# A change to a kernel

A Trainium2 kernel in raw Bass. Each change is traced through the code before it is run; then its result is given, and at the end why.

## The inputs

From the reference program:

~~~python
D_MODEL = 1024
BATCH = 1
SEQ = 1024
DEPTH = 1
DEC_BATCH = 8
DEC_SEQ = 8
PAST_LEN = 8192
PAGE_SIZE = 128
POOL_WINDOWS = (2, 4, 8, 16)
POOL_GROUPS = len(POOL_WINDOWS)
POOL_GROUP_DIM = D_MODEL // 8
POOL_WIDTH = POOL_GROUPS * POOL_GROUP_DIM
POOL_HIST = max(POOL_WINDOWS) - 1
ML_HEADS = 4
ML_WIDTH = D_MODEL
ML_HEAD_DIM = ML_WIDTH // ML_HEADS
ML_CHUNK = 64
M_INIT = -1e30
D_FF = ((8 * D_MODEL + 3 * 256 - 1) // (3 * 256)) * 256
EPS = 1e-6
IN_WIDTHS = (POOL_WIDTH, ML_WIDTH, ML_WIDTH, ML_WIDTH, ML_WIDTH, ML_HEADS, ML_HEADS, D_MODEL, D_MODEL)
N_IN = sum(IN_WIDTHS)
IN_SPLITS = tuple(sum(IN_WIDTHS[:i + 1]) for i in range(len(IN_WIDTHS) - 1))
kernel_name = "hybrid_pool_mlstm_adaln_decode_step"
_drawn_inputs = setup_inputs
def setup_inputs(seed: int = 0) -> dict:
    key = jax.random.key(seed)
    ks = jax.random.split(key, 32)
    nrm = lambda i, shape, s=1.0: jax.random.normal(ks[i], shape, jnp.float32) * s
    D, H, DK = D_MODEL, ML_HEADS, ML_HEAD_DIM
    return {
        "x_prompt": nrm(0, (BATCH, SEQ, D)),
        "x_sample": nrm(1, (DEC_BATCH, DEC_SEQ, D)),
        "c_prompt": nrm(2, (BATCH, D)),
        "c_sample": nrm(3, (DEC_BATCH, D)),
        "state_pool": nrm(4, (DEPTH, DEC_BATCH, POOL_HIST, POOL_WIDTH)),
        "state_mlstm_c": nrm(5, (DEPTH, DEC_BATCH, H, DK, DK), 0.5),
        "state_mlstm_n": nrm(6, (DEPTH, DEC_BATCH, H, DK), 0.5),
        "state_mlstm_m": nrm(7, (DEPTH, DEC_BATCH, H)),
        "g_mix": 1.0 + nrm(8, (DEPTH, D), 0.02),
        "g_ffn": 1.0 + nrm(9, (DEPTH, D), 0.02),
        "g_final": 1.0 + nrm(10, (D,), 0.02),
        "w_ada": nrm(11, (DEPTH, D, 6 * D), 0.5 * D ** -0.5),
        "b_ada": nrm(12, (DEPTH, 6 * D), 0.02),
        "w_in": nrm(13, (DEPTH, D, N_IN), D ** -0.5),
        "b_igate": nrm(14, (DEPTH, H), 0.1),
        "b_fgate": jnp.linspace(3.0, 6.0, H, dtype=jnp.float32)[None, :] + nrm(15, (DEPTH, H), 0.1),
        "w_pool": nrm(16, (DEPTH, POOL_GROUPS, POOL_GROUP_DIM, POOL_GROUP_DIM), POOL_GROUP_DIM ** -0.5),
        "s_pool": 0.5 + nrm(17, (DEPTH, POOL_WIDTH), 0.1),
        "g_head": 1.0 + nrm(18, (DEPTH, ML_WIDTH), 0.02),
        "w_branch_pool": nrm(19, (DEPTH, POOL_WIDTH, D), POOL_WIDTH ** -0.5),
        "w_branch_mlstm": nrm(20, (DEPTH, ML_WIDTH, D), ML_WIDTH ** -0.5),
        "w_out": nrm(21, (DEPTH, D, D), D ** -0.5),
        "w_gate_up": nrm(22, (DEPTH, D, 2 * D_FF), D ** -0.5),
        "w_down": nrm(23, (DEPTH, D_FF, D), D_FF ** -0.5),
    }
def setup_inputs(seed=0):
    import zlib
    import numpy as np
    out = dict(_drawn_inputs(seed))
    spreads = {}
    factors = {'g_ffn': 8.0, 'g_final': 8.604, 's_pool': 3.757, 'g_head': 27.84}
    for name, (base, spread) in spreads.items():
        noise = np.random.default_rng([zlib.crc32(name.encode()), seed]).standard_normal(out[name].shape)
        drawn = base * np.exp(spread * noise) if base else spread * noise
        out[name] = __import__('jax').numpy.asarray(drawn.astype(out[name].dtype))
    for name, factor in factors.items():
        out[name] = (out[name] * factor).astype(out[name].dtype)
    return out
~~~

## The kernel

This version passes the check below. Parts that the changes do not touch are left out, as marked.

~~~python
from contextlib import ExitStack
import concourse.bass as bass
from concourse import mybir
F32 = mybir.dt.float32
F32R = mybir.dt.float32r
ALU = mybir.AluOpType
ACT = mybir.ActivationFunctionType
ds = bass.ds
P = 128
D = 1024
KT = D // P
SEQ = 1024
NB, NT = 8, 8
SMP = NB * NT
T = SEQ + SMP
TT = 9
CH = ((0, 384), (384, 768), (768, T))
GRP = 1 + NB
PW = 512
PG = PW // P
HIST = 15
H = 4
# ... lines 23 to 33 left out
NA = 6 * KT
V_MIX, V_FFN, V_FIN, V_HEAD, V_POOL, V_ADA = 0, 8, 16, 24, 32, 36
NV = V_ADA + NA
SH1, SC1, GT1, SH2, SC2, GT2 = (KT * j for j in range(6))
Z_U, Z_Q, Z_K, Z_V, Z_O, Z_GP, Z_GM, Z_X, Z_D = 0, 4, 12, 20, 28, 36, 44, 52, 60
GATE_COL = PW + 4 * D
# ... lines 40 to 48 stand in the diff
R_COLS = R_L1 + 14
R_L2 = R_L1 + 32
RPC = 23
R_UT = R_L2 + NCK * RPC
# ... lines 53 to 59 stand in the diff
    if n < U_BM:
        return T_BP + 2 * (n - U_BP) + 1
# ... lines 62 to 68 left out
def trunk(nc, x_prompt, x_sample, c_prompt, c_sample, state_pool, state_c, state_n, state_m,
# ... lines 70 to 75 left out
    negg_dram = nc.dram_tensor("negg_rows", (HC, CK), F32).ap()
    tab_s_dram = nc.dram_tensor("tab_s", (5, HC, NT), F32).ap()
    decay_dram = nc.dram_tensor("decay_rows", (2, HC), F32).ap()
    top = ExitStack()
    with top:
        top.enter_context(nc.allow_non_contiguous_dma(reason="single columns of gates, stabilisers and normalisers"))
        def sem(name):
            return top.enter_context(nc.semaphore(name))
        def sb(stack, name, shape, dt=F32):
            return stack.enter_context(nc.sbuf_tensor(name, shape, dt))
        ident = sb(top, "ident", [P, P])
        ones = sb(top, "ones", [P, P])
        vec = sb(top, "vec", [P, NV])
        mod = sb(top, "mod", [P, NA, GRP])
        amp1 = sb(top, "amp1", [P, KT, GRP])
        amp2 = sb(top, "amp2", [P, KT, GRP])
        epsc = sb(top, "epsc", [P, 1])
# ... lines 93 to 96 left out
        act_lo = sb(top, "act_lo", [P, KT, T], F32R)
        stage = sb(top, "stage", [P, 2, T])
        dec = sb(top, "dec", [P, 2, HC])
        colp = sb(top, "colp", [P, 4, HC])
        scol = sb(top, "scol", [SMP, 4, H])
# ... lines 102 to 113 stand in the diff
        hrow = sb(early, "hrow", [NB * HIST, PW])
# ... lines 115 to 120 stand in the diff
        win = sb(mixer, "win", [P, 2, HIST + SEQ])
        mixer.close()
        gtab = ExitStack()
        sb(gtab, "over_xtok", [P, TT * D])
        gates = sb(gtab, "gates", [8, T])
# ... lines 126 to 134 left out
        hmT = sb(top, "hmT", [P, KT, T])
# ... lines 136 to 177 left out
        sq = sb(top, "sq", [P, T])
        ssq = sb(top, "ssq", [P, T])
# ... lines 180 to 184 left out
        dT = sb(brn, "dT", [P, 2, T])
        brn.close()
        ffn = ExitStack()
        a_hi = sb(ffn, "a_hi", [P, 2, T], F32R)
        a_lo = sb(ffn, "a_lo", [P, 2, T], F32R)
# ... lines 190 to 196 stand in the diff
        misc = top.enter_context(nc.psum_tensor("misc", [P, 2, 512], F32))
# ... lines 198 to 213 stand in the diff
        lnterm_ready, cummax_ready, mprow_ready = sem("lnterm_ready"), sem("cummax_ready"), sem("mprow_ready")
        g_ready, gexp_ready, tables_ready = sem("g_ready"), sem("gexp_ready"), sem("tables_ready")
        tables_out, tables_in = sem("tables_out"), sem("tables_in")
        ext_in, d_out = sem("ext_in"), sem("d_out")
        qkv_in, mls_init, chunk_prep = pair("qkv_in"), sem("mls_init"), sem("chunk_prep")
        weights_exp, inter_ready = sem("weights_exp"), sem("inter_ready")
        msq_ready, hstd_ready, hf_ready = sem("msq_ready"), sem("hstd_ready"), sem("hf_ready")
        outs = sem("outs")
        head_in, cs_out = pair("head_in"), pair("cs_out")
        vs_init, head_prep, head_keys, head_kb = sem("vs_init"), sem("head_prep"), sem("head_keys"), sem("head_kb")
        pe_passed, pool_passed = sem("pe_passed"), sem("pool_passed")
        n_ready, nO_ready = sem("n_ready"), sem("nO_ready")
        d_in = pair("d_in")
        yphi_ready = sem("yphi_ready")
        gin_in, oin_in = pair("gin_in"), pair("oin_in")
# ... lines 229 to 239 stand in the diff
            return k % 2, k // 2 + i * (per // 2)
        def wait_full(eng, sems, k, i=0, per=0, inc=1):
            slot, n = turn(k, i, per)
            eng.wait_ge(sems[slot], n * inc + inc)
# ... lines 244 to 247 left out
        def tile(k, c, lo=0, hi=None):
            return dense[:, 3 * (k % 2) + c, lo:CH[c][1] - CH[c][0] if hi is None else hi]
        def tile_wide(k):
            return dense[:, 3 * (k % 2):3 * (k % 2) + 2, 0:384]
        def wide(ap):
            return ap[:, 0:768].rearrange("p (c t) -> p c t", c=2)
        def bank(r, n=512, rows=P):
            return misc[0:rows, r % 2, 0:n]
# ... lines 256 to 258 left out
            return ap.unsqueeze(2).to_broadcast([P, NB, NT])
        def row(ap3, k):
# ... lines 261 to 266 stand in the diff
            def w_cols(w, col, n=P):
                return w[:, ds(col, n)].rearrange("(k p) n -> p k n", p=P)
            def load(n, src, i=0, per=0, kt=KT):
                wait_free(sp, raw_free, n, i, per)
                sp.dma_start(raw[:, n % 2, :].rearrange("p (k n) -> p k n", k=kt), src).then_inc(raw_in[n % 2], 16)
            def ada_load(a, i=0, per=0):
                wait_free(sp, ada_free, a, i, per)
                sp.dma_start(ada_w[:, a % 2, :, :], w_cols(w_ada[0], i * (256 * per) + 256 * a, 256)
# ... lines 275 to 293 stand in the diff
            sp.wait_ge(gates_out, 32)
            for n, h0 in (("ig", 0), ("fg", H)):
                sp.dma_start(tab[n][:, 0:CK], gate_rows_p[h0:h0 + H].rearrange("h (c t) -> (h c) t", t=CK)
                             ).then_inc(gates_in, 16)
                sp.dma_start(tab[n][:, CK:GL], gate_rows_s[h0:h0 + H].rearrange("h (c t) -> (h c) t", t=NT)
                             ).then_inc(gates_in, 16)
# ... lines 300 to 308 stand in the diff
            for j, n in enumerate(("r", "winter", "emt", "wend16", "negg")):
                sp.dma_start(tab_s_dram[j], tab[n][:, CK:GL]).then_inc(tables_out, 16)
            for j, col in enumerate((CK - 1, GL - 1)):
                sp.dma_start(decay_dram[j].rearrange("(r o) -> r o", o=1), tab["winter"][:, col:col + 1]
# ... lines 313 to 319 left out
            sp.dma_start(negg_s[:, :, :].rearrange("p h t -> p (h t)"),
                         tab_s_dram[4].rearrange("r t -> (r t)").partition_broadcast(SMP)).then_inc(tables_in, 16)
            for q in range(4):
                for h in range(H):
                    sp.dma_start(scol[:, q, h:h + 1],
# ... lines 325 to 332 stand in the diff
                col = PW + 3 * D + g * D + (2 * H if g else 0) + P * (j % 2)
                load(U_L2 + j, w_cols(w_in[0], i * 256 + col), i, per)
            def chunk_load(c, ci):
                sp.dma_start(qkv[:, c, :, :], z[Z_Q:Z_O, :, ds(ci * CK, CK)].rearrange("j p t -> p j t")
                             ).then_inc(qkv_in[c], 16)
                src = negg_dram.rearrange("(h c) t -> c h t", h=H)[ds(ci, 1)].rearrange("o h t -> (o h) t")
                sp.dma_start(neggb[:, c, :, :], src.partition_broadcast(P)).then_inc(qkv_in[c], 16)
            for j in range(2):
                l2_load(j)
            sp.wait_ge(x_spilled, 16)
# ... lines 343 to 446 left out
            for tt in range(TT):
                sp.wait_ge(ytok_act, tt + 1)
                sp.wait_ge(ytok_dve, tt + 1)
                dst = y_prompt[0, tt * P:(tt + 1) * P] if tt < 8 else y_sample.rearrange("b t d -> (b t) d")
# ... lines 451 to 454 left out
        def _(pool):
            step = [0]
            def link(ins):
                step[0] += 1
                ins.then_inc(pool_step, 1)
                pool.wait_ge(pool_step, step[0])
            pool.memset(ones[:, :], 1.0).then_inc(consts_ready, 1)
            pool.memset(epsc[:, :], EPS).then_inc(consts_ready, 1)
# ... lines 463 to 468 stand in the diff
            for g in range(PG):
# ... lines 470 to 473 left out
            for s in range(2):
                pool.wait_ge(stage_out[s], 2 * 16)
            for g in range(PG):
                pool.dma_start(ext_p[:, g, HIST:HIST + SEQ], z[Z_U + g, :, 0:SEQ]).then_inc(ext_in, 16)
                pool.dma_start(ext_s[:, g, :, HIST:HIST + NT], smp3(z[Z_U + g, :, SEQ:T])).then_inc(ext_in, 16)
            pool.wait_ge(ext_in, 2 * PG * 16)
            wait_full(pool, round_free, R_COLS + 1)
            for g in range(PG):
                for smp_part in (False, True):
# ... lines 483 to 488 left out
                    src, span, turn_ = ext, 1, 0
                    while span < 2 << g:
                        dst, turn_ = bufs[turn_], 1 - turn_
                        link(pool.tensor_tensor(cut(dst, 2 * span - 1, n), cut(src, 2 * span - 1, n),
                                                cut(src, span - 1, n - span), ALU.add))
                        src, span = dst, 2 * span
                    dst = bufs[turn_]
# ... lines 496 to 540 left out
            with pool.Fori(0, H // 2) as i:
                for s in range(2):
# ... lines 543 to 549 left out
                    pool.sem_inc(pool_passed, 1)
# ... lines 551 to 557 left out
                    pool.sem_inc(pool_passed, 1)
# ... lines 559 to 564 stand in the diff
                kw_ = {} if bias is None else {"bias": bias}
                act.activation(wide(dst), tile_wide(k), func, scale=scale, **kw_)
                return act.activation(dst[:, 768:T], tile(k, 2), func, scale=scale, **kw_)
            def split_hi(n, i=0, per=0):
                wait_full(act, raw_in, n, i, per, inc=16)
                act.activation(w_hi[:, n % 2, :], raw[:, n % 2, :], ACT.Copy).then_inc(hi_ready, 1)
            def modulation(r, m, a=None, i=0, per=0, mdyn=None):
                wait_full(act, round_full, r, i, per)
                if a is not None:
                    act.sem_inc(ada_free[a % 2], 1)
                if mdyn is None:
                    out, b = mod[:, m, :], vec[:, V_ADA + m:V_ADA + m + 1]
# ... lines 577 to 614 stand in the diff
            act.activation(wide(gates[:, :]), dense[0:8, s:s + 2, 0:384], ACT.Identity, bias=gbias[:, 0:1]
                           ).then_inc(gates_ready, 1)
            act.activation(gates[:, 768:T], dense[0:8, s + 2, 0:320], ACT.Identity, bias=gbias[:, 0:1]
                           ).then_inc(gates_ready, 1)
            act.wait_ge(gates_ready, 2)
            act.sem_inc(tile_free[T_GATE % 2], 1)
            split_hi(2)
            def evac(k, part, i=0, per=0):
                if part == 0:
                    wait_full(act, tile_full, k, i, per)
# ... lines 625 to 677 left out
            def chunk_act(c, i, slot):
# ... lines 679 to 685 left out
                if slot in (0, 1):
                    r = rb + 1 + slot
                    wait_full(act, round_full, r, i, 2 * RPC)
                    for a in range(2):
                        h = 2 * slot + a
                        ins = act.activation(kw[:, h, :], bank(r)[:, HD * a:HD * a + HD], ACT.Copy,
                                             scale=cur[:, c, 3, h:h + 1])
# ... lines 693 to 757 left out
            with act.Fori(0, 4) as i:
                for j in range(2):
                    k = T_BM + j
                    wait_full(act, gin_in, 8 + j, i, 2, 16)
                    act.activation(stage[:, k % 2, :], stage[:, k % 2, :], ACT.Sigmoid).then_inc(gsig_ready, 1)
                    wait_full(act, tile_full, k, i, 2)
                    split_hi(U_BM + 2 + j, i, 2)
            for k in range(KT):
                act.wait_ge(m32_ready, k + 1)
                act.activation(act_hi[:, k, :], hmT[:, k, :], ACT.Copy).then_inc(mhi_ready, 1)
            with act.Fori(0, 4) as i:
# ... lines 769 to 776 stand in the diff
            def silu(k, f, i, per=12):
                wait_full(act, tile_full, k, i, per)
                act.wait_ge(a32_ready, i * 2 + (f + 1))
                copy2(k, sil[:, :], ACT.Silu).then_inc(sil_ready, 1)
            def ffn_act(i, last=False):
# ... lines 782 to 796 left out
                for j in (4, 5):
                    wait_full(act, tile_full, last_tile(n + j), i, 12)
# ... lines 799 to 804 left out
            for k in range(KT):
                act.wait_ge(x2_ready, KT * (FI - 1) + k + 1)
# ... lines 807 to 817 stand in the diff
                if tt >= 2:
                    act.wait_ge(y_out[tt % 2], 16 * (tt // 2))
                act.activation(ytok[0:rows, tt % 2, 0:512], dense[0:rows, 3 * (k % 2), :], ACT.Copy,
                               scale=rcol[0:rows, tt:tt + 1]).then_inc(ytok_act, 1)
        @block.vector
        def _(dve):
# ... lines 824 to 826 left out
            def link(ins):
                steps[0] += 1
                ins.then_inc(dve_step, 1)
                dve.wait_ge(dve_step, now())
# ... lines 831 to 847 left out
            def low_rows(k, src, hi_sem, out_sem):
                dve.wait_ge(hi_sem, k + 1)
                dve.tensor_tensor(act_lo[:, k, :], src, act_hi[:, k, :].bitcast(F32), ALU.subtract).then_inc(out_sem, 1)
# ... lines 851 to 881 stand in the diff
            low_rows(KT - 1, h32[:, (KT - 1) % 2, :], hhi_ready, h_ready)
# ... lines 883 to 906 left out
            for h in range(H):
                c = slice(h * NCK, (h + 1) * NCK)
                link(dve.tensor_tensor_scan(mnext[:, c], rows2[:, 1, c], rows2[:, 0, c], NEG, ALU.max, ALU.add))
            dve.tensor_copy(mprow[:, :].rearrange("p (h c) -> p h c", h=H)[:, :, 1:NCK],
                            mnext[:, :].rearrange("p (h c) -> p h c", h=H)[:, :, 0:NCK - 1]).then_inc(mprow_ready, 1)
# ... lines 912 to 918 stand in the diff
            link(dve.tensor_scalar(tab["negg"][:, :], tab["g"][:, :], -1.0, None, ALU.mult))
            for a, cols in enumerate(parts):
                link(dve.tensor_copy(ngend[:, a:a + 1], tab["negg"][:, cols.stop - 1:cols.stop]))
            dve.tensor_tensor(tab["mt"][:, :], tab["b"][:, :], tab["g"][:, :], ALU.add).then_inc(g_ready, 1)
# ... lines 923 to 925 left out
            wait_full(dve, round_full, R_COLS)
# ... lines 927 to 1082 left out
            with dve.Fori(0, 4) as i:
                enter(i, 6)
                for j in range(2):
# ... lines 1086 to 1096 left out
                    dve.tensor_tensor(x1[:, SEQ:T], gsm[:, 0, :], xin[:, SEQ:T], ALU.add).then_inc(tile_free[k % 2], 1)
                    wait_full(dve, tile_free, k, i, 2)
                    link(dve.tensor_tensor(sq[:, :], x1, x1, ALU.mult))
                    link(dve.tensor_tensor(ssq[:, :], ssq[:, :], sq[:, :], ALU.add))
                    split_lo(U_OUT + 2 + j, i, 2)
                leave(4, 6)
            dve.sem_inc(xsum_ready, 1)
# ... lines 1104 to 1116 stand in the diff
            low_rows(KT - 1, h32[:, (KT - 1) % 2, :], h2hi_ready, h2_ready)
            dve.wait_ge(h2_ready, KT)
            def silu_taken(k, m):
                dve.wait_ge(sil_ready, m)
                dve.sem_inc(tile_free[k % 2], 1)
            def ffn_dve(i, last=False):
# ... lines 1123 to 1140 left out
                for o in range(KT):
# ... lines 1142 to 1150 left out
                    dve.tensor_tensor(smp3(g), smp3(tile(t, 2, 256, 320)), per_batch(gt[:, 1:GRP]), ALU.mult
                                      ).then_inc(tile_free[t % 2], 1)
                    wait_full(dve, tile_free, t, i, 12)
                    dve.tensor_tensor(x1[:, SEQ:T], g, x1[:, SEQ:T], ALU.add).then_inc(x2_ready, 1)
                    if o % 4 == 3 and not last:
                        split_lo(n + 6 + o // 4, i, 6)
            silu_taken(T_FFN, 1)
            split_lo(U_FFN + 2)
# ... lines 1159 to 1178 stand in the diff
                if tt >= 2:
                    dve.wait_ge(y_out[tt % 2], 16 * (tt // 2))
                dve.tensor_scalar(ytok[0:rows, tt % 2, 512:1024], dense[0:rows, 3 * (k % 2) + 1, :],
                                  rcol[0:rows, tt:tt + 1], None, ALU.mult).then_inc(ytok_dve, 1)
        @block.tensor
        def _(pe):
# ... lines 1185 to 1196 left out
            def take(r, i=0, per=0):
                wait_free(pe, round_free, r, i, per)
            def give(ins, r):
                ins.then_inc(round_full[r % 2], 1)
# ... lines 1201 to 1207 left out
            def two_units(n, k, ready):
                for j in range(2):
                    halves(n + j)
                    free_tile(k + j)
                for kk in range(KT):
# ... lines 1213 to 1228 stand in the diff
                for j in range(TT):
                    rows = P if j < 8 else SMP
                    c = j // 3
                    ins = pe.transpose(tile(k, c, P * (j - 3 * c), P * (j - 3 * c) + rows),
                                       xtok[0:rows, j, P * k:P * k + P], ident[0:rows, 0:rows])
                ins.then_inc(tile_full[k % 2], 1)
            def sum_partitions(k, src):
                free_tile(k)
# ... lines 1237 to 1244 stand in the diff
                take(r, i, per)
                for kk in range(KT):
# ... lines 1247 to 1256 stand in the diff
                rb = R_SEG[part]
                def body(i, per):
# ... lines 1259 to 1285 left out
            rows = NB * HIST
# ... lines 1287 to 1416 left out
            with pe.Fori(1, 4) as i:
# ... lines 1418 to 1424 stand in the diff
                for j in range(1 if first else 0, ups):
                    unit(n + j, k + j, i, 6, tper=12)
                wait_full(pe, tile_free, k + 2, i, 12)
# ... lines 1428 to 1436 left out
            with pe.Fori(1, FI - 1) as i:
# ... lines 1438 to 1449 stand in the diff
                if tt < 2:
                    free_tile(k)
                else:
                    pe.wait_ge(ytok_act, tt - 1)
                    pe.wait_ge(ytok_dve, tt - 1)
# ... lines 1455 to 1457 left out
                ins.then_inc(tile_full[k % 2], 1)
# ... lines 1459 to 1475 left out
    for i, shape in enumerate(_OUTS):
# ... lines 1477 to 1480 left out
~~~

## The check

Each version is built for the chip and then run in the instruction-level simulator with its race detector on. The run must end, and the outputs must be finite and agree with the reference within bounds. A version can fail by a data race, a semaphore race, a deadlock, NaN or inf, wrong values, a read of memory that it has not written, or a refusal by the build. The simulator fills memory that was never written with NaN and refuses most reads of bytes that still belong to an earlier tile. The race detector takes semaphore waits and drains, with what follows from them, as order. Queue order serves between TensorE's matmuls and transposes, except in the row-tile case below; on another engine it does not order a compute instruction's write after an earlier compute instruction's read, whatever the distance. It also counts as data races, when nothing orders them, two engines on one PSUM bank and 32-partition quadrant, reads included; two matmuls from different row tiles of one tiling mode into one bank and quadrant; and two Pool instructions in which different Q7 cores both read or both write the same 16 partitions, the cores being counted from each operand's start partition. A wait on an engine's compute instruction covers its earlier compute instructions. Most reads of SBUF or PSUM bytes last written under another tensor's name are refused, padding included.

## Change 1, to the kernel above

~~~diff
--- before.py
+++ after.py
@@ -40,9 +40,11 @@
 U_L1, U_L2, U_BP, U_BM, U_OUT, U_FFN = 1, 29, 53, 57, 65, 73
 T_SS, T_GATE, T_L1, T_L2, T_YP, T_BP, T_BM, T_OUT, T_N2, T_FFN = 8, 9, 10, 38, 62, 66, 74, 82, 90, 91
 T_Y = T_FFN + 6 * FT
-R_VEC, R_CT, R_ADA = 0, 1, 2
+R_CT, R_VEC, R_ADA = 0, 1, 2
 ADA0 = 20
-R_L1 = R_ADA + ADA0
+A_NORM = KT
+R_SS = R_ADA + 2 * (A_NORM - 1)
+R_L1 = R_ADA + ADA0 + 1
 L1_CUTS = ((0, 2), (2, 4), (4, 6), (6, 14))
 R_SEG = (R_L1, R_L1, R_L1 + 2, R_L1 + 4)
 R_GATES = R_L1 + 8
@@ -53,7 +55,11 @@
 R_SMP = R_UT + 2
 RPH = 21
 R_NOUT = R_SMP + H * RPH
-R_Y = R_NOUT + 1
+R_N2 = R_NOUT + 1
+R_Y = R_N2 + 1
+def ada_rounds(a):
+    r = R_ADA + 2 * a + (a >= A_NORM - 1)
+    return r, r + 1
 def last_tile(n):
     if n < U_BP:
         return n + T_GATE
@@ -102,12 +108,13 @@
         negg_s = sb(top, "negg_s", [SMP, H, SMP])
         gbias = sb(top, "gbias", [8, 1])
         mprev = sb(top, "mprev", [HC, 2])
+        rcol = sb(top, "rcol", [P, TT])
         early = ExitStack()
         xtok = sb(early, "xtok", [P, TT, D])
         xn = xtok[:, :, :].rearrange("p j d -> p (j d)")[:, 0:KT * T].rearrange("p (k t) -> p k t", t=T)
         xT = sb(early, "xT", [P, KT, T])
         ada_w = sb(early, "ada_w", [P, 2, KT, 256])
-        xsq = sb(early, "xsq", [P, T])
+        xsq = sb(early, "xsq", [P, 2, T])
         xssq = sb(early, "xssq", [P, T])
         cT = sb(early, "cT", [P, KT, GRP])
         vrow = sb(early, "vrow", [NV, P])
@@ -115,6 +122,7 @@
         early.close()
         h32 = stage
         cc, csig = stage[0:GRP, 0, 0:D], stage[0:GRP, 1, 0:D]
+        mod_rows = negg_s[0:GRP, :, :].rearrange("p h t -> p (h t)")
         mixer = ExitStack()
         ext_p = sb(mixer, "ext_p", [P, PG, HIST + SEQ])
         ext_s = sb(mixer, "ext_s", [P, PG, NB, HIST + NT])
@@ -190,7 +198,6 @@
         a32 = sb(ffn, "a32", [P, 2, T])
         sil = sb(ffn, "sil", [P, T])
         gsm = sb(ffn, "gsm", [P, 2, SMP])
-        rcol = sb(ffn, "rcol", [P, TT])
         ytok = sb(ffn, "ytok", [P, 2, D])
         ffn.close()
         dense = top.enter_context(nc.psum_tensor("dense", [P, 6, 512], F32))
@@ -198,16 +205,18 @@
         def pair(name):
             return [sem(name + "0"), sem(name + "1")]
         consts_ready = sem("consts_ready")
+        c_in = sem("c_in")
         small_in, nrow_in, ulast_in, wpool_in = sem("small_in"), sem("nrow_in"), sem("ulast_in"), sem("wpool_in")
         x_in = [sem(f"x_in{j}") for j in range(3)]
         raw_in, raw_free = pair("raw_in"), pair("raw_free")
         ada_in, ada_free = pair("ada_in"), pair("ada_free")
-        hi_ready, lo_ready = sem("hi_ready"), sem("lo_ready")
+        hi_ready = sem("hi_ready")
         tile_full, tile_free = pair("tile_full"), pair("tile_free")
         round_full, round_free = pair("round_full"), pair("round_free")
-        stage_full, stage_out = sem("stage_full"), pair("stage_out")
+        stage_out = pair("stage_out")
         csig_ready, silu_ready = sem("csig_ready"), sem("silu_ready")
-        ssq_ready, std_ready, x_spilled = sem("ssq_ready"), sem("std_ready"), sem("x_spilled")
+        xsq_ready, ssq_ready, xn_ready = sem("xsq_ready"), sem("ssq_ready"), sem("xn_ready")
+        std_ready, diag_ready, x_spilled = sem("std_ready"), sem("diag_ready"), sem("x_spilled")
         h32_ready, hhi_ready, h_ready = sem("h32_ready"), sem("hhi_ready"), sem("h_ready")
         dve_step, act_step, pool_step = sem("dve_step"), sem("act_step"), sem("pool_step")
         gates_ready, gates_out, gates_in = sem("gates_ready"), sem("gates_out"), sem("gates_in")
@@ -229,11 +238,11 @@
         gsig_ready, osig_ready = sem("gsig_ready"), sem("osig_ready")
         yml32_ready, ymlhi_ready, yml_ready = sem("yml32_ready"), sem("ymlhi_ready"), sem("yml_ready")
         m32_ready, mhi_ready, m_ready = sem("m32_ready"), sem("mhi_ready"), sem("m_ready")
-        xsum_ready, std2_ready = sem("xsum_ready"), sem("std2_ready")
+        xsum_ready, x1n_ready = sem("xsum_ready"), sem("x1n_ready")
         h2f_ready, h2hi_ready, h2_ready = sem("h2f_ready"), sem("h2hi_ready"), sem("h2_ready")
         sil_ready, a32_ready, ahi_ready = sem("sil_ready"), sem("a32_ready"), sem("ahi_ready")
         x2_ready, x2sq_ready, x2sum_ready = sem("x2_ready"), sem("x2sq_ready"), sem("x2sum_ready")
-        rstd3_ready, rcol_ready, xg_ready = sem("rstd3_ready"), sem("rcol_ready"), sem("xg_ready")
+        rcol_ready, xg_ready = sem("rcol_ready"), sem("xg_ready")
         ytok_act, ytok_dve, y_out = sem("ytok_act"), sem("ytok_dve"), pair("y_out")
         def turn(k, i=0, per=0):
             assert per % 2 == 0
@@ -261,6 +270,9 @@
             return ap3[:, ds(k, 1), :].rearrange("p o t -> p (o t)")
         def zrow(k):
             return z[ds(k, 1)].rearrange("o p t -> (o p) t")
+        vecs = ((V_MIX, g_mix[0]), (V_FFN, g_ffn[0]), (V_FIN, g_final), (V_HEAD, g_head[0]), (V_POOL, s_pool[0]),
+                (V_ADA, b_ada[0]))
+        small = 13 * 16
         block = top.enter_context(nc.Block())
         @block.sync
         def _(sp):
@@ -275,19 +287,22 @@
                              ).then_inc(ada_in[a % 2], 16)
             xp = x_prompt[0].rearrange("(j p) d -> p j d", p=P)
             sp.dma_start(xtok[:, 0:8, 0:512], xp[:, :, 0:512]).then_inc(x_in[0], 16)
+            for r, v in vecs:
+                n = v.shape[0] // P
+                sp.dma_start(vrow[r:r + n, :], v.rearrange("(k p) -> k p", p=P)).then_inc(small_in, 16)
             sp.dma_start(xtok[0:SMP, 8, :], x_sample.rearrange("b t d -> (b t) d")).then_inc(x_in[2], 16)
+            ada_load(0)
             sp.dma_start(xtok[:, 0:8, 512:1024], xp[:, :, 512:1024]).then_inc(x_in[1], 16)
-            for a in range(ADA0 // 2):
+            for a in range(1, ADA0 // 2):
                 ada_load(a)
-                if a == 5:
-                    load(0, w_cols(w_in[0], GATE_COL))
-                if a == 7:
-                    load(1, w_cols(w_in[0], 0))
+                if a in (5, 6):
+                    load(a - 5, w_cols(w_in[0], GATE_COL if a == 5 else 0))
+            for j in range(2):
+                ada_load(ADA0 // 2 + j)
+                load(2 + j, w_cols(w_in[0], P * (1 + j)))
             for s in range(2):
                 sp.wait_ge(tile_free[s], KT // 2)
             sp.dma_start(z[Z_X:Z_X + KT].rearrange("k p t -> p k t"), xT[:, :, :]).then_inc(x_spilled, 16)
-            load(2, w_cols(w_in[0], P))
-            load(3, w_cols(w_in[0], 2 * P))
             sp.wait_ge(gates_ready, 2)
             sp.dma_start(gate_rows_p, gates[:, 0:SEQ]).then_inc(gates_out, 16)
             sp.dma_start(gate_rows_s, gates[:, SEQ:T]).then_inc(gates_out, 16)
@@ -300,9 +315,9 @@
             def l1_loads(lo, hi):
                 with sp.Fori(lo, hi) as i:
                     for j in range(2):
-                        ada_load(ADA0 // 2 + j, i, 2)
                         for n in (4 + 2 * j, 5 + 2 * j):
                             load(n, w_cols(w_in[0], i * (4 * P) + P * (n - U_L1)), i, 4)
+                        ada_load(ADA0 // 2 + 2 + j, i, 2)
             l1_loads(0, 4)
             sp.wait_ge(tables_ready, 1)
             sp.dma_start(negg_dram, tab["negg"][:, 0:CK]).then_inc(tables_out, 16)
@@ -325,8 +340,6 @@
                                  tab_s_dram[q, h * NB:(h + 1) * NB].rearrange("b (t o) -> (b t) o", o=1)
                                  ).then_inc(tables_in, 16)
             l1_loads(4, 6)
-            for a in (ADA0 // 2 + 12, ADA0 // 2 + 13):
-                ada_load(a)
             load(28, w_cols(w_in[0], 27 * P))
             def l2_load(j, i=0, per=0):
                 g = j // 2
@@ -463,6 +476,16 @@
             link(pool.memset(ident[:, :], 0.0))
             pool.affine_select(out=ident[:, :], in_=ident[:, :], compare_op=ALU.not_equal, fill=1.0,
                                base=0, pattern=[[-1, P]], channel_multiplier=1).then_inc(consts_ready, 1)
+            for k in range(KT):
+                pool.wait_ge(xsq_ready, k + 1)
+                if k == 0:
+                    pool.tensor_copy(xssq[:, :], xsq[:, 0, :]).then_inc(ssq_ready, 1)
+                else:
+                    pool.wait_ge(ssq_ready, k)
+                    pool.tensor_tensor(xssq[:, :], xssq[:, :], xsq[:, k % 2, :], ALU.add).then_inc(ssq_ready, 1)
+            wait_full(pool, tile_free, T_SS)
+            for k in range(KT):
+                pool.tensor_tensor(xn[:, k, :], xT[:, k, :], xssq[:, :], ALU.mult).then_inc(xn_ready, 1)
             pool.wait_ge(h_ready, KT)
             pool.wait_ge(x_spilled, 16)
             pool.memset(zeros[:, :], 0.0).then_inc(consts_ready, 1)
@@ -559,6 +582,20 @@
                     for b in range(NB):
                         pool.tensor_scalar(kb[:, b, :], ks[:, :], wmask[:, s, b:b + 1], None, ALU.mult
                                            ).then_inc(head_kb, 1)
+            wait_full(pool, tile_free, T_N2)
+            for k in range(KT):
+                if k >= 2:
+                    pool.wait_ge(h2f_ready, k - 1)
+                pool.tensor_tensor((sil[:, :], a32[:, 0, :])[k % 2], hmT[:, k, :], ssq[:, :], ALU.mult
+                                   ).then_inc(x1n_ready, 1)
+            for k in range(KT):
+                pool.wait_ge(x2sq_ready, k + 1)
+                s = (sq, sil)[k % 2][:, :]
+                if k == 0:
+                    pool.tensor_copy(ssq[:, :], s).then_inc(x2sum_ready, 1)
+                else:
+                    pool.wait_ge(x2sum_ready, k)
+                    pool.tensor_tensor(ssq[:, :], ssq[:, :], s, ALU.add).then_inc(x2sum_ready, 1)
         @block.scalar
         def _(act):
             def copy2(k, dst, func=ACT.Copy, scale=1.0, bias=None):
@@ -577,38 +614,61 @@
                 else:
                     out, b = mod[:, ds(mdyn, 1), :].rearrange("p o g -> p (o g)"), vec[:, ds(mdyn + V_ADA, 1)]
                 act.activation(out, bank(r, GRP), ACT.Identity, bias=b).then_inc(round_free[r % 2], 1)
-            vecs = ((V_MIX, g_mix[0]), (V_FFN, g_ffn[0]), (V_FIN, g_final), (V_HEAD, g_head[0]), (V_POOL, s_pool[0]),
-                    (V_ADA, b_ada[0]))
-            act.dma_start(cc[0:1, :], c_prompt).then_inc(small_in, 16)
-            act.dma_start(cc[1:GRP, :], c_sample).then_inc(small_in, 16)
-            for r, v in vecs:
-                n = v.shape[0] // P
-                act.dma_start(vrow[r:r + n, :], v.rearrange("(k p) -> k p", p=P)).then_inc(small_in, 16)
+            def col_std(r):
+                wait_full(act, round_full, r)
+                act.activation(rcol[:, 0:8], bank(r, 8), ACT.Sqrt, scale=1.0 / D, bias=epsc[:, 0:1]).then_inc(std_ready, 1)
+                act.activation(rcol[0:SMP, 8:9], bank(r, 9, SMP)[:, 8:9], ACT.Sqrt, scale=1.0 / D,
+                               bias=epsc[0:SMP, 0:1]).then_inc(std_ready, 1)
+                act.wait_ge(std_ready, 2 * (1 + (R_SS, R_N2, R_Y).index(r)))
+                act.sem_inc(round_free[r % 2], 1)
+            act.dma_start(cc[0:1, :], c_prompt).then_inc(c_in, 16)
+            act.dma_start(cc[1:GRP, :], c_sample).then_inc(c_in, 16)
             act.dma_start(hrow[:, :], state_pool[0].rearrange("b t c -> (b t) c")).then_inc(small_in, 16)
             act.dma_start(gbias[0:H, :], b_igate[0].rearrange("(h o) -> h o", o=1)).then_inc(small_in, 16)
             act.dma_start(gbias[H:2 * H, :], b_fgate[0].rearrange("(h o) -> h o", o=1)).then_inc(small_in, 16)
             for h in range(H):
                 act.dma_start(mprev[h * NB:(h + 1) * NB, 1:2], state_m[0, :, h:h + 1]).then_inc(small_in, 16)
-            act.wait_ge(small_in, 15 * 16)
+            act.wait_ge(c_in, 2 * 16)
             act.activation(csig, cc, ACT.Sigmoid).then_inc(csig_ready, 1)
-            for k in range(KT):
+            def squares(k):
                 wait_full(act, tile_full, k)
-                copy2(k, xT[:, k, :])
-                if k >= 1:
-                    act.wait_ge(ssq_ready, k)
-                copy2(k, xsq[:, :], ACT.Square).then_inc(tile_free[k % 2], 1)
-            act.wait_ge(ssq_ready, KT)
-            act.wait_ge(consts_ready, 3)
-            wait_full(act, tile_full, T_SS)
-            copy2(T_SS, xsq[:, :], ACT.Sqrt, 1.0 / D, epsc[:, 0:1]).then_inc(std_ready, 1)
-            wait_full(act, round_free, R_VEC)
-            for m in range(ADA0):
-                modulation(R_ADA + m, m, m // 2 if m % 2 else None)
-            split_hi(0)
-            split_hi(1)
-            for k in range(KT):
+                if k >= 2:
+                    act.wait_ge(ssq_ready, k - 1)
+                copy2(k, xsq[:, k % 2, :], ACT.Square).then_inc(xsq_ready, 1)
+            def h_high(k):
                 act.wait_ge(h32_ready, k + 1)
                 act.activation(act_hi[:, k, :], h32[:, k % 2, :], ACT.Copy).then_inc(hhi_ready, 1)
+            squares(0)
+            squares(1)
+            act.wait_ge(consts_ready, 3)
+            for a in range(ADA0 // 2):
+                r0, r1 = ada_rounds(a)
+                wait_full(act, round_full, r0)
+                act.sem_inc(ada_free[a % 2], 1)
+                if a == 0:
+                    act.wait_ge(silu_ready, 1)
+                act.activation(mod_rows, bank(r0, 256, GRP), ACT.Copy).then_inc(round_free[r0 % 2], 1)
+                if a + 2 < KT:
+                    squares(a + 2)
+                if a == 0:
+                    wait_full(act, round_free, R_VEC)
+                wait_full(act, round_full, r1)
+                for m in (2 * a, 2 * a + 1):
+                    ins = act.activation(mod[:, m, :], bank(r1, 2 * GRP)[:, GRP * (m % 2):GRP * (m % 2) + GRP],
+                                         ACT.Identity, bias=vec[:, V_ADA + m:V_ADA + m + 1])
+                ins.then_inc(round_free[r1 % 2], 1)
+                if a == A_NORM - 2:
+                    col_std(R_SS)
+                if a == A_NORM - 1:
+                    wait_full(act, tile_full, T_SS)
+                    copy2(T_SS, xssq[:, :]).then_inc(tile_free[T_SS % 2], 1)
+                    split_hi(0)
+                    split_hi(1)
+                if a == A_NORM:
+                    h_high(0)
+            for k in range(1, KT):
+                h_high(k)
+            act.wait_ge(small_in, small)
             wait_full(act, tile_full, T_GATE)
             act.wait_ge(x_spilled, 16)
             s = 3 * (T_GATE % 2)
@@ -769,8 +829,9 @@
                 for j in range(2):
                     wait_full(act, tile_full, T_OUT + j, i, 2)
                     split_hi(U_OUT + 2 + j, i, 2)
+            col_std(R_N2)
             wait_full(act, tile_full, T_N2)
-            copy2(T_N2, sq[:, :], ACT.Sqrt, 1.0 / D, epsc[:, 0:1]).then_inc(std2_ready, 1)
+            copy2(T_N2, ssq[:, :]).then_inc(tile_free[T_N2 % 2], 1)
             for k in range(KT):
                 act.wait_ge(h2f_ready, k + 1)
                 act.activation(act_hi[:, k, :], h32[:, k % 2, :], ACT.Copy).then_inc(h2hi_ready, 1)
@@ -807,11 +868,11 @@
                 if k >= 2:
                     act.wait_ge(x2sum_ready, k - 1)
                 act.activation((sq, sil)[k % 2][:, :], hmT[:, k, :], ACT.Square).then_inc(x2sq_ready, 1)
-            wait_full(act, round_full, R_Y)
-            act.activation(rcol[:, 0:8], bank(R_Y, 8), ACT.Sqrt, scale=1.0 / D, bias=epsc[:, 0:1]).then_inc(rstd3_ready, 1)
-            act.activation(rcol[0:SMP, 8:9], bank(R_Y, 9, SMP)[:, 8:9], ACT.Sqrt, scale=1.0 / D,
-                           bias=epsc[0:SMP, 0:1]).then_inc(rstd3_ready, 1)
-            act.wait_ge(rcol_ready, 2)
+                act.wait_ge(x2sq_ready, k + 1)
+                act.activation(hmT[:, k, :], hmT[:, k, :], ACT.Copy, scale=vec[:, V_FIN + k:V_FIN + k + 1]
+                               ).then_inc(xg_ready, 1)
+            col_std(R_Y)
+            act.wait_ge(rcol_ready, 3 * 2)
             for tt in range(TT):
                 k, rows = T_Y + tt, P if tt < 8 else SMP
                 wait_full(act, tile_full, k)
@@ -851,31 +912,44 @@
             dve.sem_inc(a32_ready, 1)
             dve.wait_ge(csig_ready, 1)
             dve.tensor_tensor(cc, cc, csig, ALU.mult).then_inc(silu_ready, 1)
+            def recip_cols(use):
+                dve.wait_ge(std_ready, 2 * use)
+                dve.reciprocal(rcol[:, 0:8], rcol[:, 0:8]).then_inc(rcol_ready, 1)
+                dve.reciprocal(rcol[0:SMP, 8:9], rcol[0:SMP, 8:9]).then_inc(rcol_ready, 1)
+                dve.wait_ge(rcol_ready, 2 * use)
+            def diagonals(dst):
+                for tt in range(TT):
+                    n = P if tt < 8 else SMP
+                    ins = dve.tensor_scalar(dst[:, P * tt:P * tt + n], ident[:, 0:n], rcol[:, tt:tt + 1], None, ALU.mult)
+                ins.then_inc(diag_ready, 1)
+            def take_x(k):
+                wait_full(dve, tile_full, k)
+                dve.wait_ge(xsq_ready, k + 1)
+                dve.tensor_copy(wide(xT[:, k, :]), tile_wide(k))
+                dve.tensor_copy(xT[:, k, 768:T], tile(k, 2)).then_inc(tile_free[k % 2], 1)
+            link(dve.memset(rcol[:, :], 0.0))
+            take_x(0)
+            take_x(1)
+            wait_full(dve, round_full, R_CT)
+            dve.tensor_copy(cT[:, :, :].rearrange("p k g -> p (k g)"), bank(R_CT, KT * GRP)).then_inc(round_free[R_CT % 2], 1)
             wait_full(dve, round_full, R_VEC)
             dve.tensor_copy(vec[:, :], bank(R_VEC, NV)).then_inc(round_free[R_VEC % 2], 1)
-            wait_full(dve, round_full, R_CT)
-            dve.tensor_copy(cT[:, :, :].rearrange("p k g -> p (k g)"), bank(R_CT, KT * GRP)).then_inc(round_free[R_CT % 2], 1)
-            for k in range(KT):
-                wait_full(dve, tile_free, k)
-                if k == 0:
-                    dve.tensor_copy(xssq[:, :], xsq[:, :]).then_inc(ssq_ready, 1)
-                else:
-                    dve.wait_ge(ssq_ready, k)
-                    dve.tensor_tensor(xssq[:, :], xssq[:, :], xsq[:, :], ALU.add).then_inc(ssq_ready, 1)
-            dve.wait_ge(std_ready, 1)
-            dve.reciprocal(xsq[:, :], xsq[:, :]).then_inc(tile_free[T_SS % 2], 1)
-            wait_full(dve, tile_free, T_SS)
-            for k in range(KT):
-                ins = dve.tensor_tensor(xn[:, k, :], xT[:, k, :], xsq[:, :], ALU.mult)
-            link(ins)
-            for m in (2 * KT - 2, 2 * KT - 1):
-                wait_full(dve, round_free, R_ADA + m)
+            for k in range(2, KT):
+                take_x(k)
+            dve.wait_ge(consts_ready, 3)
+            recip_cols(1)
+            dve.wait_ge(ssq_ready, KT)
+            diagonals(xsq[:, 0, :])
+            for r in ada_rounds(A_NORM - 1):
+                wait_full(dve, round_free, r)
+            wait_full(dve, round_free, R_VEC)
             link(dve.scalar_tensor_tensor(out=amp1[:, :, :], in0=mod[:, SC1:SC1 + KT, :], scalar=1.0,
                                           in1=vec[:, V_MIX:V_MIX + KT].unsqueeze(2).to_broadcast([P, KT, GRP]),
                                           op0=ALU.add, op1=ALU.mult))
             split_lo(0)
             split_lo(1)
             for k in range(KT):
+                dve.wait_ge(xn_ready, k + 1)
                 norm_rows(k, xn[:, k, :], amp1, SH1, h32_ready, h_ready)
                 if k:
                     low_rows(k - 1, h32[:, (k - 1) % 2, :], hhi_ready, h_ready)
@@ -912,7 +986,7 @@
             wait_full(dve, round_full, R_GATES + 1)
             dve.tensor_copy(mprev[:, 0:1], bank(R_GATES + 1, 1, HC)).then_inc(round_free[(R_GATES + 1) % 2], 1)
             wait_full(dve, round_free, R_GATES + 1)
-            dve.wait_ge(small_in, 15 * 16)
+            dve.wait_ge(small_in, small)
             dve.wait_ge(cummax_ready, 2)
             for a, cols in enumerate(parts):
                 link(dve.tensor_scalar(tab["g"][:, cols], tab["cm"][:, cols], mprev[:, a:a + 1], None, ALU.max))
@@ -1104,13 +1178,12 @@
             link(dve.scalar_tensor_tensor(out=amp2[:, :, :], in0=mod[:, SC2:SC2 + KT, :], scalar=1.0,
                                           in1=vec[:, V_FFN:V_FFN + KT].unsqueeze(2).to_broadcast([P, KT, GRP]),
                                           op0=ALU.add, op1=ALU.mult))
-            dve.wait_ge(std2_ready, 1)
-            dve.reciprocal(sq[:, :], sq[:, :]).then_inc(tile_free[T_N2 % 2], 1)
-            wait_full(dve, tile_free, T_N2)
+            recip_cols(2)
+            diagonals(sq)
             for k in range(KT):
                 s = (sil, a32[:, 0, :])[k % 2]
                 s = s[:, :]
-                link(dve.tensor_tensor(s, hmT[:, k, :], sq[:, :], ALU.mult))
+                dve.wait_ge(x1n_ready, k + 1)
                 norm_rows(k, s, amp2, SH2, h2f_ready, h2_ready)
                 if k:
                     low_rows(k - 1, h32[:, (k - 1) % 2, :], h2hi_ready, h2_ready)
@@ -1159,20 +1232,7 @@
             with dve.Fori(0, FI - 1) as i:
                 ffn_dve(i)
             ffn_dve(FI - 1, last=True)
-            for k in range(KT):
-                dve.wait_ge(x2sq_ready, k + 1)
-                s = (sq, sil)[k % 2][:, :]
-                if k == 0:
-                    dve.tensor_copy(ssq[:, :], s).then_inc(x2sum_ready, 1)
-                else:
-                    dve.wait_ge(x2sum_ready, k)
-                    dve.tensor_tensor(ssq[:, :], ssq[:, :], s, ALU.add).then_inc(x2sum_ready, 1)
-                dve.tensor_scalar(hmT[:, k, :], hmT[:, k, :], vec[:, V_FIN + k:V_FIN + k + 1], None, ALU.mult
-                                  ).then_inc(xg_ready, 1)
-            dve.wait_ge(rstd3_ready, 2)
-            dve.reciprocal(rcol[:, 0:8], rcol[:, 0:8]).then_inc(rcol_ready, 1)
-            dve.reciprocal(rcol[0:SMP, 8:9], rcol[0:SMP, 8:9]).then_inc(rcol_ready, 1)
-            dve.wait_ge(rcol_ready, 2)
+            recip_cols(3)
             for tt in range(TT):
                 k, rows = T_Y + tt, P if tt < 8 else SMP
                 wait_full(dve, tile_full, k)
@@ -1213,16 +1273,7 @@
                     pe.wait_ge(ready, kk + 1)
                     for j in range(2):
                         products(k + j, n + j, P * kk, kk, kk == KT - 1, act_hi, act_lo)
-            pe.wait_ge(consts_ready, 3)
-            pe.wait_ge(small_in, 15 * 16)
-            give(pe.transpose(bank(R_VEC, NV), vrow[:, :], ident[0:NV, 0:NV]), R_VEC)
-            pe.wait_ge(silu_ready, 1)
-            for k in range(KT):
-                ins = pe.transpose(misc[:, R_CT % 2, GRP * k:GRP * k + GRP], stage[0:GRP, 0, P * k:P * k + P],
-                                   ident[0:GRP, 0:GRP])
-            give(ins, R_CT)
-            pe.wait_ge(x_in[2], 16)
-            for k in range(KT):
+            def turn_x(k):
                 if k % 4 == 0:
                     pe.wait_ge(x_in[k // 4], 16)
                 free_tile(k)
@@ -1237,8 +1288,46 @@
                 for c, (t0, t1) in enumerate(CH):
                     ins = pe.matmul(tile(k, c), ones[:, :], src[:, t0:t1], start=True, stop=True)
                 ins.then_inc(tile_full[k % 2], 1)
-            pe.wait_ge(ssq_ready, KT)
-            sum_partitions(T_SS, xssq)
+            def col_sums(r, src):
+                take(r)
+                for tt in range(TT):
+                    rows = P if tt < 8 else SMP
+                    ins = pe.matmul(misc[0:rows, r % 2, tt:tt + 1], src[:, P * tt:P * tt + rows], ones[:, 0:1],
+                                    start=True, stop=True)
+                give(ins, r)
+            pe.wait_ge(consts_ready, 3)
+            pe.wait_ge(x_in[2], 16)
+            turn_x(0)
+            turn_x(1)
+            pe.wait_ge(silu_ready, 1)
+            for k in range(KT):
+                ins = pe.transpose(misc[:, R_CT % 2, GRP * k:GRP * k + GRP], stage[0:GRP, 0, P * k:P * k + P],
+                                   ident[0:GRP, 0:GRP])
+            give(ins, R_CT)
+            pe.wait_ge(small_in, small)
+            give(pe.transpose(bank(R_VEC, NV), vrow[:, :], ident[0:NV, 0:NV]), R_VEC)
+            for a in range(ADA0 // 2):
+                r0, r1 = ada_rounds(a)
+                wait_full(pe, ada_in, a, inc=16)
+                take(r0)
+                for kk in range(KT):
+                    ins = pe.matmul(bank(r0, 256, GRP), cT[:, kk, :], ada_w[:, a % 2, kk, :],
+                                    start=(kk == 0), stop=(kk == KT - 1))
+                give(ins, r0)
+                if a + 2 < KT:
+                    turn_x(a + 2)
+                take(r1)
+                wait_full(pe, round_free, r0)
+                for col in range(2):
+                    ins = pe.transpose(misc[:, r1 % 2, GRP * col:GRP * col + GRP], mod_rows[:, P * col:P * col + P],
+                                       ident[0:GRP, 0:GRP])
+                give(ins, r1)
+                if a == A_NORM - 2:
+                    pe.wait_ge(ssq_ready, KT)
+                    col_sums(R_SS, xssq)
+                if a == A_NORM - 1:
+                    pe.wait_ge(diag_ready, 1)
+                    sum_partitions(T_SS, xsq[:, 0, :])
             def ada(r, a, col, i=0, per=0, aper=0):
                 if col == 0:
                     wait_full(pe, ada_in, a, i, aper, 16)
@@ -1247,10 +1336,6 @@
                     ins = pe.matmul(bank(r, GRP), ada_w[:, a % 2, kk, P * col:P * col + P], cT[:, kk, :],
                                     start=(kk == 0), stop=(kk == KT - 1))
                 give(ins, r)
-            wait_full(pe, round_free, R_CT)
-            for a in range(ADA0 // 2):
-                for col in range(2):
-                    ada(R_ADA + 2 * a + col, a, col)
             two_units(0, T_GATE, h_ready)
             def l1_part(part):
                 lo, hi = L1_CUTS[part]
@@ -1418,7 +1503,9 @@
                 for j in range(2):
                     unit(U_OUT + j, T_OUT + j, i, 2)
             pe.wait_ge(xsum_ready, 1)
-            sum_partitions(T_N2, ssq)
+            col_sums(R_N2, ssq)
+            pe.wait_ge(diag_ready, 2)
+            sum_partitions(T_N2, sq)
             def ffn_pe(i, first=False, last=False):
                 n, k = U_FFN + 1, T_FFN + 1
                 ups = 3 if last else 4
@@ -1438,12 +1525,7 @@
                 ffn_pe(i)
             ffn_pe(FI - 1, last=True)
             pe.wait_ge(x2sum_ready, KT)
-            take(R_Y)
-            for tt in range(TT):
-                rows = P if tt < 8 else SMP
-                ins = pe.matmul(misc[0:rows, R_Y % 2, tt:tt + 1], ssq[:, P * tt:P * tt + rows], ones[:, 0:1],
-                                start=True, stop=True)
-            give(ins, R_Y)
+            col_sums(R_Y, ssq)
             pe.wait_ge(xg_ready, KT)
             for tt in range(TT):
                 k, rows = T_Y + tt, P if tt < 8 else SMP
~~~

### Trace

1. The hunks in order.
 - Constants: R_CT=0, R_VEC=1, new R_SS, R_N2 and ada_rounds; R_L1 and later rounds move up.
 - SBUF: rcol moves to top, xsq gains a second slot, mod_rows is a view of negg_s.
 - Semaphores: c_in, xsq_ready, xn_ready, diag_ready and x1n_ready added; lo_ready, stage_full, std2_ready and rstd3_ready dropped.
 - sync: vrow loads, earlier ada and raw loads, later spill of xT.
 - Pool: sums of squares into xssq and ssq, products into xn and into sil/a32.
 - scalar: squares, col_std, mod_rows, the final hmT scaling.
 - vector: take_x, recip_cols, diagonals.
 - tensor: turn_x interleaved with ada, col_sums, transposes of mod_rows.

2. Are rounds contiguous? For a=0..6, ada_rounds gives 2,3 through 14,15. R_SS = 2+14 = 16. a=7 gives 17,18; a=8 gives 19,20; a=9 gives 21,22; R_L1 = 2+20+1 = 23. R_N2 follows R_NOUT and R_Y follows R_N2. No index is skipped or doubled.

3. Do counts fit the slots? take(2) needs round_free[0]≥1, the vector copy of R_CT, so cT is present. take(3) needs round_free[1]≥1, which is R_VEC. R_SS needs round_full[0]≥9: rounds 0..14 even are eight, then 16. At a=7, take(17) needs round_free[1]≥8 (1..15) and take(18) needs round_free[0]≥9, met by the `sem_inc` in col_std at a=6. Counts agree.

4. Shapes of the new ada form. `cT[:, kk, :]` is [128,9] stationary and ada_w is [128,256] moving, so the output is [9,256], 1 KiB in one bank. mod_rows is 4*64=256 wide on 9 partitions. Each transpose takes [9,128] to [128,9]; columns 0..8 and 9..17 match `GRP * (m % 2)`. The tensor engine waits `wait_full(pe, round_free, r0)` before reading mod_rows. scalar waits for round_full r1 before the next write. The later DMA into negg_s follows tables_ready, which follows the gates.

5. Tiles of x. turn_x(0) fills slot 0; squares(0) reads it and raises xsq_ready to 1; only then does `dve.wait_ge(xsq_ready, k + 1)` let vector read those banks. Could tile_free come too early? It is on vector's last copy, after both readers. turn_x(2) needs take_x(0), which precedes every later wait on vector. For k=7, squares(7) runs at a=5 and needs ssq_ready≥6. No two engines share a bank unordered.

6. xsq slots: squares(2) needs ssq_ready≥1, so Pool has read slot 0; squares(7) needs six. Pool waits for its own ssq_ready between sums. `diagonals(xsq[:, 0, :])` follows ssq_ready≥8, so the k=6 read is over.

7. Are all rcol bytes written? Column 8 is computed on 64 partitions, yet `rcol[:, tt:tt+1]` reads 128. `link(dve.memset(rcol[:, :], 0.0))` gave rows 64..127 zero, and no later write touches them; zero times identity is zero. scalar's first write follows this memset through take_x(0), turn_x(2) and on. The diagonal summed by ones gives each column's reciprocal on every partition.

8. T_SS: PE needs diag_ready≥1; scalar copies into xssq after R_SS was complete, so PE's read of xssq is finished. Pool waits tile_free[0]≥5. Is take_x(7), on slot 1, also covered? diag_ready comes after it on vector, and PE and scalar carry that order to Pool. xn lies in xtok under the same tensor name, and its 8704 elements fit 9216.

9. Could the start lock up? scalar a=7 needs ada 7 and raw 0,1; sync issues raw 0 after ada 5 and raw 1 after ada 6. h_high(0) at a=8 needs norm_rows(0), which needs xn_ready 1 and split_lo(0), split_lo(1), and both halves' split_hi calls are already issued. PE at a=7 waits on diag_ready, which needs scalar's work at a=6. sync's ada 10 needs ada 8; load(2) needs split_lo(0); ada 11 needs ada 9; load(3) needs split_lo(1). The spill comes after and is needed only by gates and zeros. The chain ends.

10. Load totals: before the L1 loop ada reaches 11; the loop loads 12+j+2i, i=0..5, so 12..23, all 24. The fourth trip ends with 19, needing ada 17, used in trip i=3; that trip's raw loads reach 19, needing `split_lo` of 17. So tables_ready is not held back. The L1 body itself is left out. small_in: 6 vectors + hrow + 2 biases + 4 states = 13, which is `small`.

11. csig and cc: c_in 32 precedes the sigmoid. Vector reuses stage as h32 only after R_CT, which PE gives after silu_ready, so vector's own read of csig is ordered too.

12. Second norm. col_sums(R_N2) follows xsum_ready. scalar's std_ready reaches 4, recip_cols(2) waits 4, diagonals go into sq, whose last vector read was linked. scalar overwrites ssq after round_full R_N2. Pool writes sil and a32: are older users of those bytes ordered? Its tile_free T_N2 wait (≥46) inherits diag_ready 2 and vector's whole past, which guarded vector's former write there. From k=2 it waits `h2f_ready, k - 1`, so slot k-2 was read.

13. Final norm. Pool rewrites ssq after x2sq_ready 1, which follows vector's wait for all eight x1n_ready. On scalar the Square reads hmT and the scaling overwrites it; `act.wait_ge(x2sq_ready, k + 1)` separates them. PE waits xg_ready 8. std_ready reaches 6, rcol_ready 6, as both readers require.

14. Legality: Pool touches only SBUF; the new matmuls write PSUM; the scale operands are [P,1]. Column sums with start set each time overwrite single columns; the Trainium skill's PSUM page says the flag clears bits, not data, so earlier columns survive.

15. Space: top grows by 36 bytes, early by 4352; the total cannot be formed. cT, vrow and hrow shift up by 4352 bytes; their neighbours are partly left out. Uses of the dropped lo_ready and stage_full in left-out lines cannot be checked.

16. Nothing printed fails. The riskiest new access is Pool's read of xT and xssq, closed by `wait_full(pool, tile_free, T_SS)` with diag_ready behind it. The forecast is a pass, with the remaining doubt in the shifted early layout.

Verdict before the run: it passes the check (chance of passing: 82 in 100).

### Result

The version passed the check.

## Why change 1 passed

A near version failed with a data race:

~~~text
RaceCondition: Single-core race (core 0)
READ(rcol) without proper synchronization with prior op WRITE(rcol) which is DVE instruction #1209, but this READ is only synchronized with DVE instructions through #1208.
Prior Instruction I-3752 : DVE Reciprocal wait:S[std_ready]>=6 out=[dt.float32@rcol_set:[[9, 128], [1, 8]]] in=[dt.float32@rcol_set:[[9, 128], [1, 8]]]  update:S[rcol_ready]++1
Current Instruction I-2358 : ACT Activation wait:S[tile_full1]>=112 out=[dt.float32@ytok_set:[[2048, 128], [1, 512]]] in=[dt.float32@dense_set+1536:[[3072, 128], [1, 512]], 0, dt.float32@rcol_set:[[9, 128], [1, 1]], 0] func=ActivationFunctionType.Copy  update:S[ytok_act]++1
~~~

From that version to this one:

~~~diff
--- before.py
+++ after.py
@@ -873,5 +873,5 @@
                                ).then_inc(xg_ready, 1)
             col_std(R_Y)
-            act.wait_ge(rcol_ready, 2)
+            act.wait_ge(rcol_ready, 3 * 2)
             for tt in range(TT):
                 k, rows = T_Y + tt, P if tt < 8 else SMP
~~~

`rcol` is now used three times. `col_std` writes square roots into it on ScalarE, and `recip_cols` inverts them on VectorE with two increments of `rcol_ready` each time, so the counts after the three uses are 2, 4 and 6. The final loop on ScalarE reads `scale=rcol[0:rows, tt:tt + 1]` and must follow the third pair. `act.wait_ge(rcol_ready, 3 * 2)` does that. VectorE's own final reads follow `dve.wait_ge(rcol_ready, 2 * use)` in `recip_cols(3)`.

The near version waited for 2, a value already reached in the first norm. Its message names the pair: the Reciprocal I-3752, with `std_ready>=6`, writes `rcol`, and the Activation I-2358 reads it, synchronised with VectorE only through #1208 while the write is #1209. In the kernel before the change only two increments of `rcol_ready` were made in all, so waiting for 2 was enough there.

The rule comes from the code and the message: a counting semaphore that keeps counting over several rounds must be waited for at its cumulative value where nothing else orders the read. What a chip would compute with the stale wait is not run; ScalarE could likely scale by the root instead of its reciprocal.

The trace in hindsight. The forecast was right. Step 13 decided it with "rcol_ready 6, as both readers require", without setting out the three pairs. Step 9 is false in "needed only by gates and zeros": the sync queue also has `sp.wait_ge(x_spilled, 16)` after the first two `l2_load` calls. Step 15 is false in "shift up by 4352 bytes": `rcol`, allocated ahead of `early`, adds 36 before padding. Steps 9 and 10 rest partly on left-out bodies, for `split_lo` freeing a raw slot and for the L1 use of ada 17. The pass settles, for the simulator, the doubts of step 15 about dropped semaphores and the shifted layout.

To carry over. To carry over: when a change makes a buffer and its counting semaphore serve several rounds, recount the increments before each wait and check that every reader, on each engine, waits for the cumulative value of its own round or for something that follows from such a wait, where nothing else orders the read.
